# A change to a kernel

A Trainium2 kernel in Tile for eight cores. Each change is traced through the code before it is run; then its result is given, and at the end why.

## The inputs

From the reference program:

~~~python
D_MODEL = 1024
BATCH = 1
SEQ = 2048
DEPTH = 1
CHUNK = 64
N_META = 16
SSD_HEADS = 16
SSD_HEAD_DIM = 64
SSD_INNER = SSD_HEADS * SSD_HEAD_DIM
SSD_GROUPS = 4
SSD_STATE = 128
SSD_CONV = 4
S5_WIDTH = D_MODEL // 2
S5_GROUP = 16
S5_GROUPS = S5_WIDTH // S5_GROUP
S5_STATE = 64
D_FF = 4 * D_MODEL
EPS = 1e-6
XBC_WIDTH = SSD_INNER + 2 * SSD_GROUPS * SSD_STATE
IN_SPLITS = (SSD_INNER, SSD_INNER + XBC_WIDTH, SSD_INNER + XBC_WIDTH + SSD_HEADS,
             SSD_INNER + XBC_WIDTH + SSD_HEADS + S5_WIDTH)
IN_WIDTH = IN_SPLITS[-1] + 2 * D_MODEL
kernel_name = "hybrid_ssd_s5_gated_encoder"
~~~

The reference program's inputs, by name, type and shape, before any split over the cores:

~~~text
x: bfloat16 [1, 2048, 1024]
meta_tokens: bfloat16 [16, 1024]
w_in: bfloat16 [1, 1024, 5648]
conv_w: bfloat16 [1, 4, 2048]
conv_b: bfloat16 [1, 2048]
dt_bias: bfloat16 [1, 16]
ssd_a_log: bfloat16 [1, 16]
ssd_d: bfloat16 [1, 16]
ssd_norm_w: bfloat16 [1, 1024]
s5_a_re: bfloat16 [1, 32, 64]
s5_a_im: bfloat16 [1, 32, 64]
s5_log_step: bfloat16 [1, 32]
s5_b_re: bfloat16 [1, 32, 64, 16]
s5_b_im: bfloat16 [1, 32, 64, 16]
s5_c_re: bfloat16 [1, 32, 16, 64]
s5_c_im: bfloat16 [1, 32, 16, 64]
s5_d: bfloat16 [1, 512]
w_glu: bfloat16 [1, 512, 2048]
w_out: bfloat16 [1, 1024, 1024]
norm_mix_w: bfloat16 [1, 1024]
norm_mlp_w: bfloat16 [1, 1024]
w_ff_in: bfloat16 [1, 1024, 4096]
w_ff_out: bfloat16 [1, 4096, 1024]
final_norm_w: bfloat16 [1024]
~~~

## The kernel

This version passes the check below. Parts that the changes do not touch are left out, as marked.

~~~python
import numpy as np
import ml_dtypes
import concourse.bass as bass
import concourse.tile as tile
from concourse import mybir
from concourse.kernels.custom_comms.mesh import tile_mesh_alltoall_device
from concourse.libnrt import PhysicalAddress, get_dma_mask_from_physical, logical_to_physical_core_id
BF = mybir.dt.bfloat16
F32 = mybir.dt.float32
ACT = mybir.ActivationFunctionType
OP = mybir.AluOpType
ALL = ("core_a", "core_b", "hbm")
GROUPS = [list(range(8))]
EPS = 1e-6
PRE = 16
TOK = 256
W = PRE + TOK
NCH = 258
TWO_PI = 2.0 * np.pi
def input_shard_spec():
    return {
        "s5_a_re": (None, ALL, None),
        "s5_a_im": (None, ALL, None),
        "s5_log_step": (None, ALL),
        "s5_b_re": (None, ALL, None, None),
        "s5_b_im": (None, ALL, None, None),
        "s5_c_re": (None, ALL, None, None),
        "s5_c_im": (None, ALL, None, None),
        "s5_d": (None, ALL),
    }
def _bf(a):
    return np.asarray(a, dtype=np.float32).astype(ml_dtypes.bfloat16)
def kernel(tc, ins, outs):
    nc = tc.nc
    V, S, G, PE, SY = nc.vector, nc.scalar, nc.gpsimd, nc.tensor, nc.sync
# ... lines 36 to 44 left out
    pow_np = np.tile(np.concatenate([np.arange(9), np.arange(7, -1, -1)]).astype(np.float32), (128, 1))
# ... lines 46 to 49 left out
    NPK = pack_np.shape[1]
# ... lines 51 to 56 left out
    with contextlib.ExitStack() as es:
# ... lines 58 to 60 left out
        wk = es.enter_context(tc.sbuf_pool(name="wk", bufs=2))
# ... lines 62 to 69 left out
        cpk = cst.tile([128, NPK], BF, name="cpk")
        S.dma_start(out=cpk[:], in_=t_pack[:, :])
        ident, mask = cpk[:, 0:128], cpk[:, 128:512]
        zmask = cpk[:, 512:640].rearrange("p (b g c) -> p b g c", b=2, g=4)
        id2, pw = cpk[:, 640:704], cpk[:, 704:721]
        stg = ea.tile([90, 128], BF, name="stg")
        S.dma_start(out=stg[80:88, :], in_=ins["norm_mix_w"][0, :].rearrange("(m p) -> m p", p=128))
        S.dma_start(out=stg[0:64, :], in_=ins["conv_w"][0, :, :].rearrange("k (m p) -> (k m) p", p=128))
        S.dma_start(out=stg[64:80, :], in_=ins["conv_b"][0, :].rearrange("(m p) -> m p", p=128))
        G.dma_start(out=stg[88:89, :].rearrange("p (a b) -> p a b", b=16), in_=ins["dt_bias"][0:1, :].unsqueeze(1).to_broadcast([1, 8, 16]))
        G.dma_start(out=stg[89:90, :].rearrange("p (a b) -> p a b", b=16), in_=ins["ssd_a_log"][0:1, :].unsqueeze(1).to_broadcast([1, 8, 16]))
        epsv = cst.tile([128, 1], F32, name="epsv")
        V.memset(epsv[:], EPS)
        hpi = cst.tile([128, 1], F32, name="hpi")
        V.memset(hpi[:], float(np.pi / 2))
        LN_SET = "natural_log_exp_and_others"
        S.preload_act_table_set(LN_SET)
        xt = sb.tile([128, 2, 1024], BF, name="xt")
        for t in range(2):
            SY.dma_start(out=xt[:, t, :], in_=x[0, bass.ds(pid * 256 + t * 128, 128), :])
        xpre = ea.tile([32, 1024], BF, name="xpre", tag="xpre")
        prev = (pid + 7) % 8
        SY.dma_start(out=xpre[0:16, :], in_=x[0, bass.ds(prev * 256 + 240, 16), :])
        G.dma_start(out=xpre[16:32, :], in_=ins["meta_tokens"][:, :])
        first = cst.tile([32, 2], F32, name="first")
        SY.dma_start(out=first[:], in_=t_first[bass.ds(pid, 1), :, :].rearrange("o r c -> (o r) c"))
        stgb = ea.tile([31, 128], BF, name="stgb")
        G.dma_start(out=stgb[0:2, :], in_=ins["s5_a_re"][0, :, :].rearrange("(b g) n -> b (g n)", g=2))
        G.dma_start(out=stgb[2:4, :], in_=ins["s5_a_im"][0, :, :].rearrange("(b g) n -> b (g n)", g=2))
        G.dma_start(out=stgb[4:5, :].rearrange("p (j c) -> p j c", j=2), in_=ins["s5_d"][0:1, :].unsqueeze(1).to_broadcast([1, 2, 64]))
        G.dma_start(out=stgb[5:7, :].rearrange("p (j c) -> p j c", j=2),
                    in_=ins["s5_log_step"][0, :].rearrange("(b g) -> b g", g=2).unsqueeze(2).to_broadcast([2, 2, 64]),
                    allow_slow_non_contiguous=True)
        G.dma_start(out=stgb[7:15, :].rearrange("p (j c) -> p j c", j=2),
                    in_=ins["ssd_d"][0, :].rearrange("(i j) -> i j", j=2).unsqueeze(2).to_broadcast([8, 2, 64]),
                    allow_slow_non_contiguous=True)
        bst = cst.tile([128, 2, 2, 16], BF, name="bst")
        cs5 = cst.tile([64, 2, 2, 64], BF, name="cs5")
        w_in = ins["w_in"][0, :, :].rearrange("(k p) n -> p k n", p=128)
        def load_in(c0, n, name):
            t = wp.tile([128, 8, 528], BF, name=name, tag="w")
            SY.dma_start(out=t[:, :, 0:n], in_=w_in[:, :, c0:c0 + n])
            return t
# ... lines 113 to 122 left out
        pwm = pM.tile([128, 512], F32, name="pwm", tag="pm")
        def warm_up(n):
            for _ in range(n):
                PE.matmul(pwm[:, 0:472], ident, cpk[:, 0:472], start=True, stop=True)
        warm_up(9)
        ps = pT.tile([128, 90], BF, name="ps_stg", tag="tr")
        PE.transpose(ps[:], stg[:], ident[0:90, 0:90])
        warm_up(8)
        vec = cst.tile([128, 90], F32, name="vec")
        V.tensor_copy(vec[:], ps[:])
        convw = vec[:, 0:64].rearrange("p (k m) -> p k m", k=4)
        nmix = vec[:, 80:88]
        identf = cst.tile([128, 128], F32, name="identf")
        G.tensor_copy(identf[:], ident)
        def rms(src, P, tag):
            ss = wk.tile([128, 1], F32, name="ss", tag="ss" + tag)
            jk = wk.tile([128, 1024], BF, name="junk", tag="junk", bufs=1)
            S.activation(jk[0:P, :], src, ACT.Square, scale=1.0 / 32.0, accum_out=ss[0:P, :])
            rs = wk.tile([128, 1], F32, name="rs", tag="rs" + tag)
            S.activation(rs[0:P, :], ss[0:P, :], ACT.Ln, bias=epsv[0:P, :])
            S.activation(rs[0:P, :], rs[0:P, :], ACT.Exp, scale=-0.5)
            return rs
        xnT = ea.tile([128, 8, W], BF, name="xnT")
        nm3 = nmix.unsqueeze(2)
        rs0 = rms(xt[:, 0, :], 128, "a")
        jv = ea.tile([128, 1024], BF, name="jv", tag="hs")
        ss = wk.tile([128, 1], F32, name="ss", tag="ssv")
        V.scalar_tensor_tensor(jv[:], xt[:, 1, :], 1.0 / 1024.0, xt[:, 1, :], OP.mult, OP.mult, accum_out=ss[:])
        rs1 = wk.tile([128, 1], F32, name="rs", tag="rsv")
        S.activation(rs1[:], ss[:], ACT.Ln, bias=epsv[:])
        S.activation(rs1[:], rs1[:], ACT.Exp, scale=-0.5)
        rsp = rms(xpre[:], 32, "p")
        psts = []
        for t, rs in enumerate((rs0, rs1)):
            xn = wk.tile([128, 1024], BF, name="xn", tag="xn", bufs=2)
            V.tensor_scalar(xn[:], xt[:, t, :], rs[:], None, OP.mult)
            pst = pT.tile([128, 8, 128], BF, name="pst", tag="tr")
            for k in range(8):
                PE.transpose(pst[:, k, :], xn[:, 128 * k:128 * k + 128], ident)
            psts.append(pst)
        rsf = cst.tile([32, 1], F32, name="rsf")
        V.tensor_tensor(rsf[:], rsp[0:32, :], first[:, 0:1], OP.mult)
        pick = cst.tile([32, 16], BF, name="pick")
        V.tensor_scalar(pick[:], cpk[0:32, NPK - 16:NPK], rsf[:], None, OP.mult)
        for t, pst in enumerate(psts):
            o = PRE + 128 * t
            V.tensor_tensor(xnT[:, 0:5, o:o + 128], pst[:, 0:5, :], nm3[:, 0:5].to_broadcast([128, 5, 128]), OP.mult)
            for k in range(5, 8):
                S.activation(xnT[:, k, o:o + 128], pst[:, k, :], ACT.Copy, scale=nmix[:, k:k + 1])
        warm_up(2)
        ppf = pA.tile([128, 8, 16], F32, name="ppf", tag="pj")
        for k in range(8):
            PE.matmul(ppf[:, k, :], xpre[:, 128 * k:128 * k + 128], pick[:], start=True, stop=True)
        V.tensor_tensor(xnT[:, :, 0:PRE], ppf[:], nm3.to_broadcast([128, 8, PRE]), OP.mult)
        def proj(wt, c, M, n0=0, n=W):
            p = pA.tile([128, 512], F32, name="pj", tag="pj")
            for k in range(8):
                PE.matmul(p[0:M, 0:n], wt[:, k, c:c + M], xnT[:, k, n0:n0 + n], start=(k == 0), stop=(k == 7))
            return p
        av = cst.tile([16, 1], F32, name="av")
        S.activation(av[:], vec[0:16, 89:90], ACT.Exp)
        V.tensor_scalar(av[:], av[:], -1.0, None, OP.mult)
        dbias = vec[0:16, 88:89]
        pdt = proj(w_u, 0, 16)
        rows = ea.tile([80, W], F32, name="rows")
        G.memset(rows[:], 0.0)
        dx = ea.tile([16, W], F32, name="dx", tag="dx")
        V.tensor_scalar(dx[:], pdt[0:16, 0:W], dbias, None, OP.add)
        dab = ea.tile([16, W], F32, name="dab", tag="dab")
        V.scalar_tensor_tensor(dab[:], dx[:], -1.0, dx[:], OP.mult, OP.max)
        S.activation(dab[:], dab[:], ACT.Exp, scale=-1.0)
        S.activation(dab[:], dab[:], ACT.Ln, bias=1.0)
        dt = ea.tile([16, W], F32, name="dt", tag="dt")
        V.scalar_tensor_tensor(dt[:], dx[:], 0.0, dab[:], OP.max, OP.add)
        V.tensor_scalar(dt[:, 0:PRE], dt[:, 0:PRE], first[0:16, 1:2], None, OP.mult)
        da = ea.tile([16, W], F32, name="da", tag="da")
        V.tensor_scalar(da[:], dt[:], av[:], None, OP.mult)
        usend = ea.tile([64, 8, W], BF, name="usend", tag="us")
        urecv = ea.tile([64, 8, W], BF, name="urecv", tag="ur")
# ... lines 202 to 207 left out
        onesr = ea.tile([16, W], F32, name="onesr", tag="onesr")
        G.memset(onesr[:], 1.0)
        cs0 = ea.tile([16, W], F32, name="cs0", tag="cs0")
        V.tensor_tensor_scan(cs0[:], onesr[:], da[:], 0.0, OP.mult, OP.add)
        cs = ea.tile([16, W], F32, name="cs")
        V.tensor_scalar(cs[:], cs0[:], cs0[:, PRE - 1:PRE], None, OP.subtract)
        dram = es.enter_context(tc.tile_pool(name="dram", bufs=1, space=bass.MemoryType.DRAM))
        cs_d = dram.tile([16, TOK], F32, name="cs_d", addr_space="Local")
        SY.dma_start(out=cs_d[:, :], in_=cs[:, PRE:W])
        V.tensor_copy(rows[0:16, :], dt[:])
        V.tensor_scalar(rows[32:48, :], cs[:], -1.0, None, OP.mult)
        S.activation(rows[64:80, :], cs[:], ACT.Exp, bias=cs[:, W - 1:W], scale=-1.0)
        tokv = []
        for (off, P) in ((0, 16), (16, 128), (144, 128)):
            pv = pT.tile([128, 80], F32, name="pv", tag="tr")
            PE.transpose(pv[0:P, :], rows[:, off:off + P], identf[0:80, 0:80])
            tv = cst.tile([128, 80], F32, name=f"tv{off}")
            V.tensor_copy(tv[0:P, :], pv[0:P, :])
            tokv.append(tv)
        ecd = cst.tile([16, 1], F32, name="ecd")
        S.activation(ecd[:], cs[:, W - 1:W], ACT.Exp)
        onesf = cst.tile([16, 128], F32, name="onesf")
        G.memset(onesf[:], 1.0)
        ecb = cst.tile([16, 128], F32, name="ecb")
        V.tensor_scalar(ecb[:], onesf[:], ecd[:], None, OP.mult)
        pdec = pT.tile([128, 16], F32, name="pdec", tag="tr")
        PE.matmul(pdec[:], ecb[:], identf[0:16, 0:16], start=True, stop=True)
        wpre = cst.tile([16, 32], F32, name="wpre")
        S.activation(wpre[:, 0:16], tokv[0][0:16, 32:48], ACT.Exp)
        V.tensor_tensor(wpre[:, 0:16], wpre[:, 0:16], tokv[0][0:16, 0:16], OP.mult)
        V.tensor_tensor(wpre[:, 16:32], tokv[0][0:16, 64:80], tokv[0][0:16, 0:16], OP.mult)
        ps2 = pT.tile([128, 31], BF, name="ps_stgb", tag="tr")
        PE.transpose(ps2[:], stgb[:], ident[0:31, 0:31])
        vecb = cst.tile([128, 31], F32, name="vecb")
        V.tensor_copy(vecb[:], ps2[:])
        lre, lim, s5d, dskf = vecb[:, 0:2], vecb[:, 2:4], vecb[:, 4:5], vecb[:, 7:15]
        st5 = cst.tile([128, 2], F32, name="st5")
        S.activation(st5[:], vecb[:, 5:7], ACT.Exp)
        lr = cst.tile([128, 2], F32, name="lr")
        V.tensor_tensor(lr[:], lre, st5[:], OP.mult)
        th = cst.tile([128, 2], F32, name="th")
        V.scalar_tensor_tensor(th[:], lim, 1.0 / TWO_PI, st5[:], OP.mult, OP.mult)
        er = cst.tile([128, 2, 17], F32, name="er")
        ph = cst.tile([128, 2, 17], F32, name="ph")
        pwb = pw.unsqueeze(1).to_broadcast([128, 2, 17])
        V.tensor_tensor(er[:], lr[:].unsqueeze(2).to_broadcast([128, 2, 17]), pwb, OP.mult)
        S.activation(er[:], er[:], ACT.Exp)
        V.tensor_tensor(ph[:], th[:].unsqueeze(2).to_broadcast([128, 2, 17]), pwb, OP.mult)
        dgs = ea.tile([128, 12, 4, 128], BF, name="dgs", tag="dgs")
        for m in range(12):
            for k in range(4):
                (V if m < 8 else G).tensor_scalar(dgs[:, m, k, :], ident, convw[:, k, m:m + 1], None, OP.mult)
        raws = []
        for i in range(4):
            rw = ea.tile([128, W + 3], BF, name=f"raw{i}")
            V.memset(rw[:, 0:3], 0.0)
            raws.append(rw)
        ones5 = ea.tile([128, NCH], F32, name="ones5")
        V.memset(ones5[:], 1.0)
        K = ea.tile([128, 9, 64], BF, name="K")
        G.memset(K[:], 0.0)
        hs = ea.tile([128, 8, 128], BF, name="hs", tag="hs")
        G.memset(hs[:, 0, :], 0.0)
        onesb = cst.tile([128, 128], BF, name="onesb")
        G.memset(onesb[:], 1.0)
        nhalf = cst.tile([128, 1], F32, name="nhalf")
        G.memset(nhalf[:], -0.5)
# ... lines 275 to 277 left out
        def silu():
            (dst, raw, m) = silus.pop(0)
            acc = pA.tile([128, 512], F32, name="pj", tag="pj")
            for k in range(4):
                PE.matmul(acc[:, 0:W], dgs[:, m, k, :], raw[:, k:k + W], start=(k == 0), stop=(k == 3))
            S.activation(dst, acc[:, 0:W], ACT.Silu, bias=vec[:, 64 + m:65 + m])
        def convd(wt, c, m, dst):
            p = proj(wt, c, 128)
            raw = raws[m % 4]
            S.copy(raw[:, 3:W + 3], p[:, 0:W])
            silus.append((dst, raw, m))
            if len(silus) > 1:
                silu()
        xsT = ea.tile([128, 8, W], BF, name="xsT")
        BT = ea.tile([128, 4, W], BF, name="BT")
        CT = ea.tile([128, 4, TOK], BF, name="CT")
        def xs_conv(m):
            convd(w_x[m // 4], 128 * (m % 4), m, xsT[:, m, :])
        MAGIC = 12582912.0
        def turns(t, src):
            V.tensor_scalar(t, src, MAGIC, MAGIC, OP.add, OP.subtract)
            V.tensor_tensor(t, src, t, OP.subtract)
        def trig(c, t):
            V.tensor_scalar(t, t, -0.5, 0.5, OP.max, OP.min)
            V.scalar_tensor_tensor(c, t, -1.0, t, OP.mult, OP.max)
        def sins(c, s_, t):
            S.activation(c, c, ACT.Sin, bias=hpi[:], scale=-TWO_PI * (1.0 - 1e-7))
            S.activation(s_, t, ACT.Sin, scale=TWO_PI * (1.0 - 1e-7))
        cr = cst.tile([128, 2, 17], F32, name="cr")
        ci = cst.tile([128, 2, 17], F32, name="ci")
        phr = cst.tile([128, 2, 17], F32, name="phr")
        turns(phr[:], ph[:])
        trig(cr[:], phr[:])
        iot = ea.tile([128, NCH], F32, name="iot")
        V.tensor_tensor_scan(iot[:], ones5[:], ones5[:], 0.0, OP.mult, OP.add)
        phc = ea.tile([128, 2, NCH], F32, name="phc", tag="phc")
        for b in range(2):
            V.tensor_scalar(phc[:, b, :], iot[:], phr[:, b, 8:9], None, OP.mult)
        cosT = ea.tile([128, 2, NCH], F32, name="cosT")
        sinT = ea.tile([128, 2, NCH], F32, name="sinT")
# ... lines 318 to 320 left out
        u2 = ea.tile([128, 4, NCH], BF, name="u2", tag="xpre")
        for j in range(2):
            uv = urecv[:, 0, :].rearrange("p (c b j) -> p b c j", b=4, j=2)[:, :, :, j]
            G.tensor_copy(u2[64 * j:64 * j + 64, :, 0:34], uv)
            for b in range(4):
                uv = urecv[:, 1:8, PRE:W].rearrange("p r (c j) -> p r c j", j=8)[:, :, :, 2 * b + j]
                (V if b < 2 else G).tensor_copy(u2[64 * j:64 * j + 64, b, 34:NCH].rearrange("p (r c) -> p r c", r=7), uv)
        dsg = ea.tile([128, 8, 128], BF, name="dsg")
        for i in range(8):
            G.tensor_scalar(dsg[:, i, :], ident, dskf[:, i:i + 1], None, OP.mult)
        xs_conv(0)
        xs_conv(1)
        cu = ea.tile([128, 2, 2, 16], F32, name="cu")
        pc2 = pT.tile([128, 2, 64], BF, name="pc", tag="tr")
        for i in range(2):
            PE.transpose(pc2[:, i, :], cs5[:, i, :, :].rearrange("p j n -> p (j n)"), ident[0:64, 0:64])
        for i in range(2):
            pcv = pc2[:, i, :].rearrange("p (b g c) -> p b g c", b=2, g=2)
# ... lines 339 to 346 left out
        den = cst.tile([128, 2], F32, name="den")
        t2 = cst.tile([128, 2], F32, name="t2")
        nr = cst.tile([128, 2], F32, name="nr")
        fre = cst.tile([128, 2], F32, name="fre")
        fim = cst.tile([128, 2], F32, name="fim")
# ... lines 352 to 365 left out
        def cmul(ore, oim, are, aim, bre, bim, shape, nm, eng=V):
            ta = cst.tile(shape, F32, name="cm" + nm)
            eng.tensor_tensor(ore, are, bre, OP.mult)
            eng.tensor_tensor(ta[:], aim, bim, OP.mult)
            eng.tensor_tensor(ore, ore, ta[:], OP.subtract)
            eng.tensor_tensor(oim, are, bim, OP.mult)
            eng.tensor_tensor(ta[:], aim, bre, OP.mult)
            eng.tensor_tensor(oim, oim, ta[:], OP.add)
        bb = ea.tile([128, 2, 2, 16], F32, name="bb")
# ... lines 375 to 377 left out
        gk = ea.tile([128, 2, 2, 8, 16], F32, name="gk", tag="gk")
        ek = ea.tile([128, 2, 2, 9, 16], F32, name="ek")
        Gr = ea.tile([128, 2, 2, 8, 64], BF, name="Gr", tag="Gr")
        Ez = ea.tile([128, 2, 2, 9, 64], BF, name="Ez")
        zneg = cst.tile([128, 2, 4, 16], BF, name="zneg")
        G.tensor_scalar(zneg[:], zmask, -1.0, None, OP.mult)
        def spread(eng, dst, src, z, n):
            s4 = [128, n, 4, 16]
            eng.tensor_tensor(dst.rearrange("p t (g c) -> p t g c", g=4), src.unsqueeze(2).to_broadcast(s4),
                              z.unsqueeze(1).to_broadcast(s4), OP.mult)
        M2 = ea.tile([128, 2, 2, 4, 128], BF, name="M2", tag="M2")
        def s5_in(b):
            s4 = [128, 8, 16]
            cmul(gk[:, 0, b], gk[:, 1, b], cr[:, b, 9:17].unsqueeze(2).to_broadcast(s4), ci[:, b, 9:17].unsqueeze(2).to_broadcast(s4),
                 bb[:, 0, b].unsqueeze(1).to_broadcast(s4), bb[:, 1, b].unsqueeze(1).to_broadcast(s4), s4, f"g{b}")
            spread(G, Gr[:, 0, b], gk[:, 0, b], zmask[:, b], 8)
            spread(V, Gr[:, 1, b], gk[:, 1, b], zmask[:, b], 8)
        def s5_m2(b):
            pm2 = pT.tile([128, 8, 128], BF, name="pm2", tag="tr")
            for i in (1, 0):
                for jb in range(4):
                    PE.transpose(pm2[:, 4 * i + jb, :], Gr[:, i, b, 2 * jb:2 * jb + 2, :].rearrange("p j c -> p (j c)"), ident)
            S.copy(M2[:, :, b], pm2[:].rearrange("p (i j) m -> p i j m", i=2))
        def s5_out(b):
            s4 = [128, 9, 16]
            cmul(ek[:, 0, b], ek[:, 1, b], cr[:, b, 0:9].unsqueeze(2).to_broadcast(s4), ci[:, b, 0:9].unsqueeze(2).to_broadcast(s4),
                 cu[:, 0, b].unsqueeze(1).to_broadcast(s4), cu[:, 1, b].unsqueeze(1).to_broadcast(s4), s4, f"e{b}", G)
        def s5_ez(b):
            spread(G, Ez[:, 0, b], ek[:, 0, b], zmask[:, b], 9)
            spread(G, Ez[:, 1, b], ek[:, 1, b], zneg[:, b], 9)
        rot_p = []
        def s5_state(b):
            pv = []
            for i in range(2):
                p = pM.tile([128, 512], F32, name="pm", tag="pm")
                for jb in range(4):
                    PE.matmul(p[:, 0:NCH], M2[:, i, b, jb, :], u2[:, jb, :], start=(jb == 0), stop=(jb == 3))
                pv.append(p)
            rot_p.append(pv)
        def s5_rotate(b):
            pv = rot_p.pop(0)
            c_, s_ = cosT[:, b, :], sinT[:, b, :]
            def tmp(nm):
                slot = {"a1": "dt", "a2": "da", "a3": "onesr", "a4": "cs0", "g1": "dx", "g2": "dab"}[nm]
                return ea.tile([128, NCH], F32, name=nm, tag=slot)
# ... lines 423 to 443 left out
        xwp = ea.tile([16, 1024], BF, name="xwp", tag="xp")
        for i in range(3):
            xw.append(ea.tile([128, 1024], BF, name=f"xw{i}", tag=f"xw{i}"))
            Bt.append(ea.tile([128, 512], BF, name=f"Bt{i}"))
            if i:
                xdt[i] = ea.tile([128, 1024], BF, name=f"xd{i}", tag=f"xd{i}")
        pxs = {}
        def px_tr(i):
            off, P = offs[i]
            pxs[i] = px = pT.tile([128, 1024], BF, name="px", tag="tr")
            for m in range(8):
                PE.transpose(px[0:P, 128 * m:128 * m + 128], xsT[:, m, off:off + P], ident)
        def scaled(eng, dst, src, s):
            n = dst.shape[1] // 64
            eng.tensor_tensor(dst.rearrange("p (h c) -> p h c", h=n), src.rearrange("p (h c) -> p h c", h=n),
                              s.unsqueeze(2).to_broadcast([dst.shape[0], n, 64]), OP.mult)
# ... lines 460 to 464 left out
        Hs = ea.tile([128, 2, 2, NCH], BF, name="Hs", tag="phc")
        G.memset(Hs[:, :, :, 0:1], 0.0)
        xs_conv(7)
        for m in range(4):
# ... lines 469 to 471 left out
            if m == 1:
                px_tr(1)
                scaled(V, xdt[1][:], pxs[1][:], tokv[1][:, 0:16])
                scaled(G, xw[1][:, 0:512], xdt[1][:, 0:512], tokv[1][:, 64:72])
                scaled(V, xw[1][:, 512:1024], xdt[1][:, 512:1024], tokv[1][:, 72:80])
            if m == 2:
                px_tr(2)
                scaled(V, xdt[2][:], pxs[2][:], tokv[2][:, 0:16])
                scaled(G, xw[2][:, 0:512], xdt[2][:, 0:512], tokv[2][:, 64:72])
                scaled(V, xw[2][:, 512:1024], xdt[2][:, 512:1024], tokv[2][:, 72:80])
        s5_m2(1)
        bdup = ea.tile([128, 2, 2, 2, 64], BF, name="bdup")
# ... lines 484 to 491 left out
        for i in range(2):
            t = wp.tile([128, 8, TOK], F32, name=f"csb{i}", tag="w")
            SY.dma_start(out=t[:].rearrange("p h l -> p (h l)"),
                         in_=cs_d[8 * i:8 * i + 8, :].rearrange("h l -> (h l)").unsqueeze(0).to_broadcast([128, 8 * TOK]))
            csb.append(t)
        w_g += [load_in(3600 + 512 * i, 512, f"w_g{i}") for i in range(2, 4)]
        px_tr(0)
        scaled(V, xw[0][0:16, :], pxs[0][0:16, :], wpre[:, 16:32])
        scaled(V, xwp[:], pxs[0][0:16, :], wpre[:, 0:16])
        accs = {}
        def c_raw(m):
            p = proj(w_x[3], 128 * m, 128)
            S.copy(raws[m][:, 3:W + 3], p[:, 0:W])
            accs[m] = wk.tile([128, TOK], F32, name="acc", tag="acc", bufs=4)
            S.activation(accs[m][:], raws[m][:, PRE:PRE + TOK], ACT.Copy, scale=convw[:, 0, 12 + m:13 + m])
        def c_conv(ms):
            for k in range(1, 4):
                for m in ms:
                    V.scalar_tensor_tensor(accs[m][:], raws[m][:, PRE + k:PRE + k + TOK], convw[:, k, 12 + m:13 + m], accs[m][:], OP.mult, OP.add)
        def c_silu(m, acc):
            S.activation(CT[:, m, :], acc[:], ACT.Silu, bias=vec[:, 76 + m:77 + m])
        c_raw(0)
        pb12 = pM.tile([128, 1024], BF, name="pb", tag="pm")
        pb0 = pM.tile([128, 1024], BF, name="pb", tag="pm")
        for i, pb in ((1, pb12[:, 0:512]), (2, pb12[:, 512:1024]), (0, pb0[:, 0:512])):
            off, P = offs[i]
            for m in range(4):
                PE.transpose(pb[0:P, 128 * m:128 * m + 128], BT[:, m, off:off + P], ident)
            S.copy(Bt[i][0:P, :], pb[0:P, :])
        c_raw(1)
        ssend = ea.tile([128, 8, 132], BF, name="ssend")
        srecv = ea.tile([128, 8, 132], BF, name="srecv")
        V.tensor_copy(ssend[:, :, 128:132].bitcast(F32), pdec[:].rearrange("p (i j) -> p i j", j=2))
        for gg in range(2):
            p = pM.tile([128, 512], F32, name="pm", tag="pm")
            for g in (2 * gg, 2 * gg + 1):
                for n, i in enumerate((1, 2, 0)):
                    P = offs[i][1]
# ... lines 530 to 534 left out
        pstate = ea.tile([128, 1024], BF, name="pstate")
        for gg in range(2):
            p = pM.tile([128, 512], F32, name="pm", tag="pm")
            for g in (2 * gg, 2 * gg + 1):
                PE.matmul(p[:, 256 * (g % 2):256 * (g % 2) + 256], Bt[0][0:16, 128 * g:128 * g + 128], xwp[:, 256 * g:256 * g + 256],
                          start=True, stop=True)
            S.copy(pstate[:, 512 * gg:512 * gg + 512], p[:])
        c_raw(2)
# ... lines 543 to 545 left out
        sz = ea.tile([128, 8, TOK], BF, name="sz")
        def zproj(m):
            p = proj(w_z[m // 4], 128 * (m % 4), 128, PRE, TOK)
            S.activation(sz[:, m, :], p[:, 0:TOK], ACT.Silu)
        hprev = srecv[:, 0, 0:128].rearrange("p (j c) -> p j c", j=2)
        V.tensor_copy(hs[:, 1, :], srecv[:, 0, 0:128])
        for q in range(1, 7):
            hc = wk.tile([128, 2, 64], F32, name="hc", tag="hc", bufs=4)
# ... lines 554 to 558 left out
        hrecv = ea.tile([128, 8, 128], BF, name="hrecv")
        tile_mesh_alltoall_device(tc, hrecv[:], hs[:], replica_groups=GROUPS, stream="h")
        s5_ez(1)
        Hin = ea.tile([128, 1024], BF, name="Hin", tag="xw1")
        s5_state(1)
        s5_rotate(1)
        dmat = cst.tile([128, 64], F32, name="dmat")
        V.tensor_scalar(dmat[:], id2, s5d, None, OP.mult)
        for m in range(8):
            zproj(m)
            if m == 5:
                pk = pM.tile([128, 512], F32, name="pm", tag="pm")
# ... lines 571 to 582 left out
        c_conv((2, 3))
        for m, acc in accs.items():
            c_silu(m, acc)
        tg = ea.tile([128, 16, TOK], BF, name="tg", tag="dgs")
        wn2 = cst.tile([128, 8], F32, name="wn2")
        V.tensor_scalar(wn2[:], vecb[:, 15:23], 2.0, None, OP.mult)
        def gate_mm(m, n):
            p = pA.tile([128, 512], F32, name="pj", tag="pj")
            for i in range(n):
                for k in range(8):
                    PE.matmul(p[:, 256 * i:256 * i + 256], w_g[(m + i) // 4][:, k, 128 * ((m + i) % 4):128 * ((m + i) % 4) + 128],
                              xnT[:, k, PRE:W], start=(k == 0), stop=(k == 7))
            return p
        def gate_act(m, n, p):
            S.activation(tg[:, m:m + n, :], p[:, 0:256 * n].rearrange("p (i c) -> p i c", i=n), ACT.Tanh, scale=0.5)
        def gate_sc(m, n):
            if m >= 8:
                V.tensor_scalar(tg[:, m:m + n, :], tg[:, m:m + n, :], 1.0, None, OP.add)
            else:
                for i in range(m, m + n):
                    V.tensor_scalar(tg[:, i, :], tg[:, i, :], wn2[:, i:i + 1], wn2[:, i:i + 1], OP.mult, OP.add)
        Bm = sb.tile([128, 8, TOK], BF, name="Bm")
        yz = xsT
        scs, pairs, pend, ebs = {}, {}, {}, {}
        def ssd_sc(g):
            psc = pM.tile([128, 512], F32, name="pm", tag="pm")
            PE.matmul(psc[:, 0:256], BT[:, g, PRE:PRE + 128], CT[:, g, :], start=True, stop=True)
            PE.matmul(psc[:, 256:384], BT[:, g, PRE + 128:W], CT[:, g, 128:256], start=True, stop=True)
            scs[g] = wk.tile([128, 384], BF, name="sc", tag="sc", bufs=2)
            V.tensor_tensor(scs[g][:], psc[:, 0:384], mask, OP.mult)
        def ssd_ar(i):
            pend[i], ebs[i] = [], []
            for h in (2 * i, 2 * i + 1):
                ar = wk.tile([128, 384], F32, name="ar", tag="ar", bufs=3)
                cb = csb[h // 8][:, h % 8, :]
                V.tensor_scalar(ar[:, 0:256], cb, tokv[1][:, 32 + h:33 + h], 0.0, OP.add, OP.min)
                V.tensor_scalar(ar[:, 256:384], cb[:, 128:256], tokv[2][:, 32 + h:33 + h], 0.0, OP.add, OP.min)
                Dm = wk.tile([128, 384], BF, name="Dm", tag="Dm", bufs=4)
                S.activation(Dm[:], ar[:], ACT.Exp)
                pend[i].append(Dm)
            for h in (2 * i, 2 * i + 1):
                eb = wk.tile([128, TOK], BF, name="eb", tag="eb", bufs=4)
                S.activation(eb[:], csb[h // 8][:, h % 8, :], ACT.Exp)
                ebs[i].append(eb)
        def ssd_cse(i):
            pairs[i] = []
            for j in range(2):
                cse = wk.tile([128, TOK], BF, name="cse", tag="cse", bufs=4)
                G.tensor_tensor(cse[:], CT[:, i // 2, :], ebs[i][j][:], OP.mult)
                pairs[i].append(cse)
        def ssd_m(i):
            for j in range(2):
                Mm = wk.tile([128, 384], BF, name="Mm", tag="Mm", bufs=4)
                V.tensor_tensor(Mm[:], pend[i][j][:], scs[i // 2][:], OP.mult)
                pairs[i][j] = (Mm, pairs[i][j])
        def ssd_b(i):
            py = pM.tile([128, 512], F32, name="pm", tag="pm")
            PE.matmul(py[:, 0:256], dsg[:, i, :], xsT[:, i, PRE:W], start=True, stop=False)
            for j, (Mm, cse) in enumerate(pairs[i]):
                o = slice(64 * j, 64 * j + 64)
                hc64 = slice(64 * (2 * i + j), 64 * (2 * i + j) + 64)
                PE.matmul(py[o, 0:256], xdt[1][:, hc64], Mm[:, 0:256], start=False, stop=False)
                PE.matmul(py[o, 128:256], xdt[2][:, hc64], Mm[:, 256:384], start=False, stop=False)
                PE.matmul(py[o, 0:256], Hin[:, hc64], cse[:], start=False, stop=True)
            pys[i] = py
        sqs, pys = {}, {}
        def ssd_y(i):
            V.tensor_tensor(yz[:, i, PRE:W], pys[i][:, 0:256], sz[:, i, :], OP.mult)
        def ssd_sq(i):
            sqs[i] = sq = wk.tile([128, TOK], BF, name="sq", tag="sq", bufs=3)
            S.activation(sq[:], yz[:, i, PRE:W], ACT.Square)
            G.tensor_tensor(tg[:, i, :], tg[:, i, :], yz[:, i, PRE:W], OP.mult)
        def ssd_c(i):
            for t in range(2):
                for n in (i - 1, i):
                    PE.matmul(pss[:, i + t - 1:i + t], sqs[n][:, 128 * t:128 * t + 128], onesb[:, 0:1], start=(n < i), stop=(n == i))
        grs, gpr = {}, {}
        def group_power(g):
            ms = wk.tile([128, 2], F32, name="ms", tag="ms")
            V.tensor_scalar(ms[:], pss[:, 2 * g:2 * g + 2], 1.0 / 256.0, EPS, OP.mult, OP.add)
            grs[g] = wk.tile([128, 2], F32, name="grs", tag="grs")
            G.tensor_tensor(grs[g][:], ms[:], nhalf[:].to_broadcast([128, 2]), OP.pow)
        def group_spread(g):
            dgr = wk.tile([128, 2, 128], BF, name="dgr", tag="rsb")
            gpr[g] = pT.tile([128, 256], F32, name="prs", tag="tr")
            for t in range(2):
                V.tensor_scalar(dgr[:, t, :], ident, grs[g][:, t:t + 1], None, OP.mult)
                PE.matmul(gpr[g][:, 128 * t:128 * t + 128], onesb[:], dgr[:, t, :], start=True, stop=True)
        def group_apply(g):
            gs = slice(2 * g, 2 * g + 2)
            V.tensor_tensor(yag[:, gs, :], tg[:, gs, :], gpr[g][:].unsqueeze(1).to_broadcast([128, 2, TOK]), OP.mult)
        def glu_mm(m):
            p = pA.tile([128, 512], F32, name="pj", tag="pj")
            for i in range(2):
                for k in range(4):
                    PE.matmul(p[:, 256 * i:256 * i + 256], w_gl[i][:, k, 128 * m:128 * m + 128], yb[:, k, :],
                              start=(k == 0), stop=(k == 3))
            return p
        def glu_a(m):
            p = glu_mm(m)
            tgl = wk.tile([128, TOK], BF, name="tgl", tag="tgl")
            S.activation(tgl[:], p[:, 256:512], ACT.Tanh, scale=0.5)
            return p, tgl
        def glu_b(m, p, tgl):
            b1_ = wk.tile([128, TOK], BF, name="b1_", tag="b1_")
            V.scalar_tensor_tensor(b1_[:], tgl[:], 1.0, p[:, 0:256], OP.add, OP.mult)
            G.tensor_tensor(Bm[:, m, :], tg[:, 8 + m, :], b1_[:], OP.mult)
        mix = Bm
        def mixed(m):
            V.tensor_tensor(mix[:, m, :], yag[:, m, :], Bm[:, m, :], OP.add)
        hin_v = hrecv[:].rearrange("p r c -> p (r c)")
        G.tensor_tensor(Hin[:, 0:512], hin_v[:, 0:512], pstate[:, 0:512], OP.add)
        G.tensor_tensor(Hin[:, 512:1024], hin_v[:, 512:1024], pstate[:, 512:1024], OP.add)
        yag = ea.tile([128, 8, TOK], BF, name="yag", tag="M2")
        ysend = ea.tile([64, 8, TOK], BF, name="ysend", tag="us")
        yrecv = ea.tile([64, 8, TOK], BF, name="yrecv", tag="ur")
        ysv = ysend[:].rearrange("p q (c i) -> p (q c) i", i=8)
        def s5_y(a):
            p = pM.tile([128, 512], F32, name="pm", tag="pm")
            seq = []
            for b in range(a + 1):
                seq.append((K[:, 2 * (a - b):2 * (a - b) + 2, :], u2[:, b, :]))
            for b in range(2):
                for i in range(2):
                    seq.append((Ez[:, i, b, 2 * a + 1:2 * a + 3, :], Hs[:, b, i, :]))
            for n, (l, r) in enumerate(seq):
                PE.matmul(p[:, 0:NCH], l.rearrange("p t c -> p (t c)"), r, start=(n == 0), stop=(n == len(seq) - 1))
            for j in range(2):
                S.activation(ysv[:, :, 2 * a + j], p[64 * j:64 * j + 64, 2:NCH], ACT.Gelu_apprx_tanh)
# ... lines 712 to 715 left out
        tile_mesh_alltoall_device(tc, yrecv[:], ysend[:], replica_groups=GROUPS, stream="y")
        yb = ea.tile([128, 4, TOK], BF, name="yb", tag="xw2")
        p45 = gate_mm(4, 2)
        gate_act(0, 2, p01)
        gate_act(2, 2, p23)
        gate_act(4, 2, p45)
        ssd_sc(0)
        ssd_ar(0)
        ssd_cse(0)
        gate_sc(0, 2)
        ssd_m(0)
        ssd_ar(1)
        gate_sc(2, 2)
        p67 = gate_mm(6, 2)
        gate_act(6, 2, p67)
        wg = ins["w_glu"][0, :, :].rearrange("(k p) n -> p k n", p=128)
        w_gl = []
        for i in range(2):
            t = wp.tile([128, 4, 1056], BF, name=f"w_gl{i}", tag="w")
            SY.dma_start(out=t[:, :, 0:1024], in_=wg[:, :, 1024 * i:1024 * i + 1024])
            w_gl.append(t)
        wo = ins["w_out"][0, :, :].rearrange("(k p) n -> p k n", p=128)
        w_o = []
        for i in range(2):
            t = wp.tile([128, 8, 528], BF, name=f"w_o{i}", tag="w")
            SY.dma_start(out=t[:, :, 0:512], in_=wo[:, :, 512 * i:512 * i + 512])
            w_o.append(t)
        pss = pT.tile([128, 16], F32, name="pss", tag="tr")
        late = [lambda: gate_sc(4, 2), lambda: gate_sc(6, 2)]
        def fill_gate(m):
            gate_act(m, 1, gate_mm(m, 1))
            late.append(lambda: gate_sc(m, 1))
        def fill_glu(m):
            p, tgl = glu_a(m)
            late.append(lambda: glu_b(m, p, tgl))
        def run_late():
            now, late[:] = late[:], []
            for f in now:
                f()
        gts = {0: (8,), 1: (9,), 2: (10, 11), 3: (12,), 4: (13,), 5: (14,), 6: (15,)}
        gls = {4: (0,), 6: (1,), 7: (2, 3)}
        for i in range(8):
            if i > 0:
                ssd_y(i - 1)
            if i < 7:
                ssd_cse(i + 1)
                ssd_m(i + 1)
            if i > 0:
                ssd_sq(i - 1)
            if i in (4, 6):
                group_power(i // 2 - 2)
            now, late[:] = late[:], []
            if i < 6:
                if i % 2 == 0:
                    ssd_sc(i // 2 + 1)
                ssd_ar(i + 2)
            for f in now:
                f()
            if i in (5, 7):
                group_apply((i - 5) // 2)
            if i == 3:
                V.tensor_copy(yb[0:64], yrecv[:].rearrange("p (k j) t -> p k j t", j=2)[:, :, 0, :])
                V.tensor_copy(yb[64:128], yrecv[:].rearrange("p (k j) t -> p k j t", j=2)[:, :, 1, :])
            for m in gts.get(i, ()):
                fill_gate(m)
            for m in gls.get(i, ()):
                fill_glu(m)
            ssd_b(i)
            if i > 1 and i % 2 == 1:
                ssd_c(i - 2)
            if i in (4, 6):
                group_spread(i // 2 - 2)
        ssd_y(7)
        group_power(2)
        ssd_sq(7)
        run_late()
        fill_glu(4)
        group_spread(2)
        fill_glu(5)
        ssd_c(7)
        group_power(3)
        group_apply(2)
        for m in range(4):
            mixed(m)
        run_late()
        fill_glu(6)
        group_spread(3)
        group_apply(3)
        fill_glu(7)
        mixed(4)
        mixed(5)
        run_late()
        mixed(6)
        mixed(7)
        order.__exit__(None, None, None)
        ea_cm.__exit__(None, None, None)
        la = es.enter_context(tc.sbuf_pool(name="la", bufs=1, reuse_waits="tile"))
        hx = la.tile([128, 2, 1024], F32, name="hx")
        hnT = la.tile([128, 8, TOK], BF, name="hnT")
        rs2 = []
        for t in range(2):
            hb = wk.tile([128, 1024], BF, name="xn", tag="xn", bufs=2)
            po = [pA.tile([128, 512], F32, name="pj", tag="pj") for _ in range(2)]
# ... lines 819 to 827 left out
            pst = pT.tile([128, 8, 128], BF, name="pst", tag="tr")
            for k in range(8):
                PE.transpose(pst[:, k, :], hb[:, 128 * k:128 * k + 128], ident)
            for q in range(2):
                V.tensor_tensor(hnT[:, 4 * q:4 * q + 4, 128 * t:128 * t + 128], pst[:, 4 * q:4 * q + 4, :],
# ... lines 833 to 835 left out
        hid = la.tile([128, 32, TOK], BF, name="hid")
        fnw = la.tile([128, 1024], BF, name="fnw")
        G.dma_start(out=fnw[:], in_=ins["final_norm_w"][:].unsqueeze(0).to_broadcast([128, 1024]))
        w_fi, w_fo = [], []
        for c in range(8):
            t = wp.tile([128, 8, 528], BF, name=f"w_fi{c}", tag="w")
            SY.dma_start(out=t[:, :, 0:512], in_=wfi[:, :, 512 * c:512 * c + 512])
            w_fi.append(t)
        for c in range(8):
            if c >= 6:
                t = la.tile([128, 4, 1024], BF, name=f"w_fo{c}")
            else:
                t = wp.tile([128, 4, 1056], BF, name=f"w_fo{c}", tag="w")
            SY.dma_start(out=t[:, :, 0:1024], in_=wfo[:, 4 * c:4 * c + 4, :])
            w_fo.append(t)
        def sq_relu(dst, p, v):
            rl = wk.tile([128, 512], BF, name="rl", tag="rl")
            S.activation(rl[:], p, ACT.Relu)
            r = rl[:].rearrange("p (a b) -> p a b", a=v)
            V.tensor_tensor(dst, r, r, OP.mult)
        def ff1_half(c, t):
            p = pA.tile([128, 512], F32, name="pj", tag="pj")
            for m in range(4):
                for k in range(8):
                    PE.matmul(p[:, 128 * m:128 * m + 128], w_fi[c][:, k, 128 * m:128 * m + 128], hnT[:, k, 128 * t:128 * t + 128],
                              start=(k == 0), stop=(k == 7))
            sq_relu(hid[:, 4 * c:4 * c + 4, 128 * t:128 * t + 128], p[:], 4)
        def ff1(c):
            for mm in range(2):
                p = pA.tile([128, 512], F32, name="pj", tag="pj")
                for m2 in range(2):
                    for k in range(8):
                        cc = 256 * mm + 128 * m2
                        PE.matmul(p[:, 256 * m2:256 * m2 + 256], w_fi[c][:, k, cc:cc + 128], hnT[:, k, :], start=(k == 0), stop=(k == 7))
                sq_relu(hid[:, 4 * c + 2 * mm:4 * c + 2 * mm + 2, :], p[:], 2)
# ... lines 871 to 876 left out
        for t in range(2):
# ... lines 878 to 880 left out
            r2 = la.tile([128, 1], F32, name=f"rs2_{t}")
            V.tensor_tensor(r2[:], r[:], r[:], OP.mult)
            rs2.append(r2)
        for c in range(4, 8):
            ff1(c)
        fin = la.tile([128, 2, 1024], BF, name="fin")
        every = [la.tile([128, 8, 1024], BF, name=f"every{t}") for t in range(2)]
        outv = out[0, :, :].rearrange("(r t p) d -> p t r d", r=8, t=2)
        def gather(t):
            with tc.collective(replica_groups=GROUPS, shared_outs=[every[t][:]], sems=7, stream=f"o{t}") as cc:
                for arm in tc.SwitchCoreId([mybir.EngineType.Pool, mybir.EngineType.SP], n=128):
# ... lines 892 to 894 left out
                    if rank == 0:
                        cc.wait_entry_barrier(synchronizes=[every[t][:]])
                        SY.dma_start(out=outv[:, t, 0], in_=fin[:, t, :])
                        for r in range(1, 8):
                            cc.wait_inc(cc.sems[r - 1], masks[r].bit_count(), acquire=[every[t][:, r, :]])
                            SY.dma_start(out=outv[:, t, r], in_=every[t][:, r, :])
                    else:
                        dst = PhysicalAddress.from_phys(phys[0], node_id=arm.node_id_4)
                        cc.remote_dma(every[t][:, rank, :], fin[:, t, :], remote_sem=cc.sems[rank - 1], pid=dst.pnc,
                                      routing_id=dst.rid, dma_engine_mask=masks[rank])
        for t in range(2):
            acc = [pM.tile([128, 512], F32, name="pm", tag="pm") for f in range(2)]
            jk = wk.tile([128, 1024], BF, name="junk", tag="junk", bufs=1)
            parts = [(0, 0, 512), (1, 0, 512)] if t == 0 else [(0, 0, 512), (1, 0, 256), (1, 256, 512)]
            ss = la.tile([128, 4], F32, name=f"fss{t}")
            def part(n):
                (f, a, b) = parts[n]
                fs = slice(512 * f + a, 512 * f + b)
                V.scalar_tensor_tensor(hx[:, t, fs], acc[f][:, a:b], rs2[t][:], hx[:, t, fs], OP.mult, OP.add)
                S.activation(jk[:, fs], hx[:, t, fs], ACT.Square, scale=1.0 / 32.0, accum_out=ss[:, n:n + 1])
                V.tensor_tensor(hx[:, t, fs], hx[:, t, fs], fnw[:, fs], OP.mult)
                if n == len(parts) - 2:
                    if n == 0:
                        V.tensor_scalar(ss[:, 3:4], ss[:, 0:1], EPS, None, OP.add)
                    else:
                        V.scalar_tensor_tensor(ss[:, 3:4], ss[:, 0:1], EPS, ss[:, 1:2], OP.add, OP.add)
            npart = len(parts)
            order = [(k, n) for k in range(32) for n in range(npart)] if t == 0 else [(k, n) for n in range(npart) for k in range(32)]
            for (k, n) in order:
                (f, a, b) = parts[n]
                PE.matmul(acc[f][:, a:b], hid[:, k, 128 * t:128 * t + 128], w_fo[k // 4][:, k % 4, 512 * f + a:512 * f + b],
                          start=(k == 0), stop=(k == 31))
                if k == 31:
                    part(n)
            rs = la.tile([128, 1], F32, name=f"frs{t}")
            S.activation(rs[:], ss[:, npart - 1:npart], ACT.Ln, bias=ss[:, 3:4])
            S.activation(rs[:], rs[:], ACT.Exp, scale=-0.5)
            V.tensor_scalar(fin[:, t, 0:640], hx[:, t, 0:640], rs[:], None, OP.mult)
            S.activation(fin[:, t, 640:1024], hx[:, t, 640:1024], ACT.Copy, scale=rs[:])
            gather(t)
~~~

## The check

Each version is built for the chip and then run in the instruction-level simulator with its race detector on. The run must end, and the outputs must be finite and agree with the reference within bounds. A version can fail by a data race, a semaphore race, a deadlock, NaN or inf, wrong values, a read of memory that it has not written, or a refusal by the build. The simulator fills memory that was never written with NaN and refuses most reads of bytes that still belong to an earlier tile. Tile gives a tile its slot at its first write; tiles of one tag take their slots in the order in which the code first writes them, while other ready work may be reordered; a deadlock over slots is found when the kernel is built.

## Change 1, to the kernel above

~~~diff
--- before.py
+++ after.py
@@ -502,14 +502,14 @@
         def c_raw(m):
             p = proj(w_x[3], 128 * m, 128)
             S.copy(raws[m][:, 3:W + 3], p[:, 0:W])
-            accs[m] = wk.tile([128, TOK], F32, name="acc", tag="acc", bufs=4)
-            S.activation(accs[m][:], raws[m][:, PRE:PRE + TOK], ACT.Copy, scale=convw[:, 0, 12 + m:13 + m])
+            accs[m] = wk.tile([128, 384], F32, name="acc", tag="ar", bufs=4)[:, 0:TOK]
+            S.activation(accs[m], raws[m][:, PRE:PRE + TOK], ACT.Copy, scale=convw[:, 0, 12 + m:13 + m])
         def c_conv(ms):
             for k in range(1, 4):
                 for m in ms:
-                    V.scalar_tensor_tensor(accs[m][:], raws[m][:, PRE + k:PRE + k + TOK], convw[:, k, 12 + m:13 + m], accs[m][:], OP.mult, OP.add)
+                    V.scalar_tensor_tensor(accs[m], raws[m][:, PRE + k:PRE + k + TOK], convw[:, k, 12 + m:13 + m], accs[m], OP.mult, OP.add)
         def c_silu(m, acc):
-            S.activation(CT[:, m, :], acc[:], ACT.Silu, bias=vec[:, 76 + m:77 + m])
+            S.activation(CT[:, m, :], acc, ACT.Silu, bias=vec[:, 76 + m:77 + m])
         c_raw(0)
         pb12 = pM.tile([128, 1024], BF, name="pb", tag="pm")
         pb0 = pM.tile([128, 1024], BF, name="pb", tag="pm")
@@ -611,15 +611,19 @@
             scs[g] = wk.tile([128, 384], BF, name="sc", tag="sc", bufs=2)
             V.tensor_tensor(scs[g][:], psc[:, 0:384], mask, OP.mult)
         def ssd_ar(i):
-            pend[i], ebs[i] = [], []
+            pend[i] = []
             for h in (2 * i, 2 * i + 1):
-                ar = wk.tile([128, 384], F32, name="ar", tag="ar", bufs=3)
+                ar = wk.tile([128, 384], F32, name="ar", tag="ar", bufs=4)
                 cb = csb[h // 8][:, h % 8, :]
                 V.tensor_scalar(ar[:, 0:256], cb, tokv[1][:, 32 + h:33 + h], 0.0, OP.add, OP.min)
                 V.tensor_scalar(ar[:, 256:384], cb[:, 128:256], tokv[2][:, 32 + h:33 + h], 0.0, OP.add, OP.min)
+                pend[i].append(ar)
+        def ssd_exp(i):
+            ebs[i] = []
+            for j in range(2):
                 Dm = wk.tile([128, 384], BF, name="Dm", tag="Dm", bufs=4)
-                S.activation(Dm[:], ar[:], ACT.Exp)
-                pend[i].append(Dm)
+                S.activation(Dm[:], pend[i][j][:], ACT.Exp)
+                pend[i][j] = Dm
             for h in (2 * i, 2 * i + 1):
                 eb = wk.tile([128, TOK], BF, name="eb", tag="eb", bufs=4)
                 S.activation(eb[:], csb[h // 8][:, h % 8, :], ACT.Exp)
@@ -656,18 +660,20 @@
             for t in range(2):
                 for n in (i - 1, i):
                     PE.matmul(pss[:, i + t - 1:i + t], sqs[n][:, 128 * t:128 * t + 128], onesb[:, 0:1], start=(n < i), stop=(n == i))
-        grs, gpr = {}, {}
+        grs, gpr, dgs_ = {}, {}, {}
         def group_power(g):
             ms = wk.tile([128, 2], F32, name="ms", tag="ms")
             V.tensor_scalar(ms[:], pss[:, 2 * g:2 * g + 2], 1.0 / 256.0, EPS, OP.mult, OP.add)
             grs[g] = wk.tile([128, 2], F32, name="grs", tag="grs")
             G.tensor_tensor(grs[g][:], ms[:], nhalf[:].to_broadcast([128, 2]), OP.pow)
+        def group_diag(g):
+            dgs_[g] = wk.tile([128, 2, 128], BF, name="dgr", tag="rsb")
+            for t in range(2):
+                V.tensor_scalar(dgs_[g][:, t, :], ident, grs[g][:, t:t + 1], None, OP.mult)
         def group_spread(g):
-            dgr = wk.tile([128, 2, 128], BF, name="dgr", tag="rsb")
             gpr[g] = pT.tile([128, 256], F32, name="prs", tag="tr")
             for t in range(2):
-                V.tensor_scalar(dgr[:, t, :], ident, grs[g][:, t:t + 1], None, OP.mult)
-                PE.matmul(gpr[g][:, 128 * t:128 * t + 128], onesb[:], dgr[:, t, :], start=True, stop=True)
+                PE.matmul(gpr[g][:, 128 * t:128 * t + 128], onesb[:], dgs_[g][:, t, :], start=True, stop=True)
         def group_apply(g):
             gs = slice(2 * g, 2 * g + 2)
             V.tensor_tensor(yag[:, gs, :], tg[:, gs, :], gpr[g][:].unsqueeze(1).to_broadcast([128, 2, TOK]), OP.mult)
@@ -686,7 +692,7 @@
         def glu_b(m, p, tgl):
             b1_ = wk.tile([128, TOK], BF, name="b1_", tag="b1_")
             V.scalar_tensor_tensor(b1_[:], tgl[:], 1.0, p[:, 0:256], OP.add, OP.mult)
-            G.tensor_tensor(Bm[:, m, :], tg[:, 8 + m, :], b1_[:], OP.mult)
+            (V if m == 7 else G).tensor_tensor(Bm[:, m, :], tg[:, 8 + m, :], b1_[:], OP.mult)
         mix = Bm
         def mixed(m):
             V.tensor_tensor(mix[:, m, :], yag[:, m, :], Bm[:, m, :], OP.add)
@@ -719,12 +725,14 @@
         gate_act(0, 2, p01)
         gate_act(2, 2, p23)
         gate_act(4, 2, p45)
+        ssd_ar(0)
+        ssd_ar(1)
+        ssd_exp(0)
         ssd_sc(0)
-        ssd_ar(0)
         ssd_cse(0)
         gate_sc(0, 2)
         ssd_m(0)
-        ssd_ar(1)
+        ssd_exp(1)
         gate_sc(2, 2)
         p67 = gate_mm(6, 2)
         gate_act(6, 2, p67)
@@ -760,19 +768,22 @@
             if i < 7:
                 ssd_cse(i + 1)
                 ssd_m(i + 1)
+            if i in (4, 6):
+                group_power(i // 2 - 2)
             if i > 0:
                 ssd_sq(i - 1)
-            if i in (4, 6):
-                group_power(i // 2 - 2)
             now, late[:] = late[:], []
             if i < 6:
                 if i % 2 == 0:
                     ssd_sc(i // 2 + 1)
                 ssd_ar(i + 2)
+                ssd_exp(i + 2)
+            if i in (5, 7):
+                group_diag((i - 5) // 2)
             for f in now:
                 f()
-            if i in (5, 7):
-                group_apply((i - 5) // 2)
+            if i == 6:
+                group_apply(0)
             if i == 3:
                 V.tensor_copy(yb[0:64], yrecv[:].rearrange("p (k j) t -> p k j t", j=2)[:, :, 0, :])
                 V.tensor_copy(yb[64:128], yrecv[:].rearrange("p (k j) t -> p k j t", j=2)[:, :, 1, :])
@@ -780,28 +791,32 @@
                 fill_gate(m)
             for m in gls.get(i, ()):
                 fill_glu(m)
+            if i in (5, 7):
+                group_spread((i - 5) // 2)
             ssd_b(i)
             if i > 1 and i % 2 == 1:
                 ssd_c(i - 2)
-            if i in (4, 6):
-                group_spread(i // 2 - 2)
         ssd_y(7)
         group_power(2)
         ssd_sq(7)
         run_late()
         fill_glu(4)
+        ssd_c(7)
+        group_diag(2)
+        group_power(3)
+        group_apply(1)
+        fill_glu(5)
         group_spread(2)
-        fill_glu(5)
-        ssd_c(7)
-        group_power(3)
+        run_late()
+        group_diag(3)
         group_apply(2)
+        fill_glu(6)
+        group_spread(3)
         for m in range(4):
             mixed(m)
-        run_late()
-        fill_glu(6)
-        group_spread(3)
+        fill_glu(7)
+        late.pop(0)()
         group_apply(3)
-        fill_glu(7)
         mixed(4)
         mixed(5)
         run_late()
~~~

### Trace

1. Hunks in order.
 - c_raw, c_conv, c_silu: `acc` leaves tag "acc" for tag "ar" at [128,384] F32, and `accs[m]` becomes the slice 0:TOK.
 - ssd_ar: "ar" goes from 3 to 4 buffers. The Exp work (Dm, eb) moves into `ssd_exp`.
 - group_spread: the diagonal build moves to `group_diag`, held in `dgs_[g]`, tag "rsb".
 - glu_b: the last multiply is on V for m = 7.
 - Prologue: ssd_ar(0), ssd_ar(1), ssd_exp(0), ssd_sc(0), and later ssd_exp(1).
 - Loop: group_power goes before ssd_sq. group_diag is at i = 5, 7, group_apply(0) at i = 6, and group_spread(0), (1) at i = 5, 7 before ssd_b.
 - Tail: diag, power, apply, spread, mixed and the late calls are reordered, with a `late.pop(0)()`.

2. Space in wk. Removed: 4 x 1024 B for "acc". Added: one more "ar" slot of 1536 B. The net is 2560 B less per partition, so space does not grow.

3. Does tag "ar" hold the accumulators correctly? The printed calls are c_raw(0), (1), (2), and the loop `for m, acc in accs.items()` covers the rest. The fourth c_raw sits in left-out lines. Four tiles fill four slots. Every accessor (the Copy, the c_conv updates, c_silu) is written before ssd_ar(0). The first ar tile, h = 0, takes the slot of accs[0] after c_silu(0, ...) has read it. c_silu needs only its accumulator, vec and CT, so nothing in it waits on a tile of ssd_ar. Both requests state bufs=4 and one shape, so the tag is consistent.

4. Is dropping the tile handle a danger, since `accs[m]` keeps only a slice? Releases are generated per tile from its recorded accessors. The kernel shows that Python references do not decide the matter: `scs` keeps every group's tile in a dictionary while tag "sc" has two buffers for four groups. The slice names the same tensor, so each access through it is recorded. `accs[m]` as an operand is [128,256] F32 in SBUF, legal for both S and V.

5. ar slots by hand. ssd_ar(0) takes slots 0 and 1, ssd_ar(1) takes 2 and 3, both before any Exp. With three buffers the fourth tile would wait on an Exp written later; with four it fits. ssd_exp(0) frees 0 and 1, and ssd_exp(1) frees 2 and 3. At i = 0, ssd_ar(2) takes 0 and 1, then ssd_exp(2) reads them. At i = 5, ssd_ar(7) and ssd_exp(7) follow each other the same way. No wait points forward.

6. Is ar written in full before the Exp reads 384 columns? `ar[:, 0:256]` and `ar[:, 256:384]` cover everything, so leftover accumulator bytes cannot be read.

7. Does ssd_m get Dm or ar? ssd_exp writes `pend[i][j] = Dm`. ssd_m(0) comes after ssd_exp(0). ssd_m(1) at i = 0 comes after the prologue's ssd_exp(1). ssd_m(i+1) at i = 3 reads pend[4], whose ssd_exp(4) ran at i = 2. At i = 6, pend[7] was made at i = 5. Dm has 4 buffers: exp(0) and exp(1) fill them, ssd_m(0) lies between, ssd_m(1) precedes ssd_exp(2), and exp(2) reuses the first pair. eb behaves alike: ssd_cse(0) frees the first pair before exp(2).

8. ssd_sc(0) now follows ssd_exp(0) but still precedes ssd_m(0), which reads `scs[0]`. ssd_cse(0) needs CT and ebs[0], both written.

9. pss columns. ssd_c(1) at i = 3 writes 0:2, ssd_c(3) at i = 5 writes 2:4, ssd_c(5) at i = 7 writes 4:6, and ssd_c(7) in the tail writes 6:8. group_power(0) at i = 4, (1) at i = 6, (2) after the loop and (3) after ssd_c(7) each read finished columns. Each start=True clears the bits of the whole bank, but every two-matmul column closes before the next opens, and the Trainium skill's PSUM page says only bits are cleared, not data. Readers on V and writers on PE in this bank are serialized by Tile's bank tracking.

10. sq has 3 buffers. At i = 3, sqs 0, 1 and 2 are live and ssd_c(1) follows. In the tail, ssd_sq(7) takes the slot of sqs[4], freed by ssd_c(5) at i = 7. Moving ssd_c(7) earlier only helps.

11. The "tr" slots are the tightest place. pT's buffer count is left out; in the passing kernel above pss is still live while prs tiles are written, so at least two exist. pss holds one until group_power(3). Take exactly two: prs must be one at a time.
 - spread(0) at i = 5, apply(0) at i = 6, spread(1) at i = 7, apply(1) in the tail.
 - spread(2) is after apply(1), apply(2) precedes spread(3), then apply(3).
 Each spread's matmul follows the previous reader in program order, so the PE never waits on a V instruction queued behind its own dependants.

12. Could spread(1) ahead of ssd_b(7) form a cycle? It needs diag(1) on V (i = 7), grs[1] on G (i = 6), pss columns 2:4 from ssd_c(3) (PE, i = 5) and apply(0) on V (i = 6). All are earlier; apply(0) needs tg 0, 1 from ssd_sq and prs 0 from i = 5. No link reaches ssd_b(7).

13. Small tags, two buffers by the pool default. grs: g = 2 reuses g = 0, last read by diag(0) at i = 5; g = 3 reuses g = 1, last read by diag(1) at i = 7. rsb: diag(2) waits on spread(0), diag(3) on spread(1). ms is read at once by G's pow. Each diag(g) precedes its spread(g): (0) and (1) within i = 5 and 7, (2) before fill_glu(5), (3) before fill_glu(6). The name `dgs_` does not collide with `dgs`.

14. Late list in the tail. The loop leaves b(2), b(3), which the first run_late takes. Then fill_glu(4), fill_glu(5) and run_late run b(4), b(5). fill_glu(6) and fill_glu(7) give [b6, b7]; pop(0) runs b6, and the final run_late runs b7. At most two p and two tgl are live, as tgl's two buffers need. gate_sc(15) was queued at i = 6 and run at i = 7, before b7 reads tg[:, 15].

15. Inputs of mixed. mixed(0..3) needs yag 0:4 from apply(0) and apply(1), and Bm 0:4 from b0..b3: written. mixed(4), (5): apply(2), b4, b5. mixed(6), (7): apply(3) and b6, b7 before. The yag slice of each group is written once, after ssd_sq has multiplied yz into tg.

16. The V form of glu_b for m = 7 reads two bf16 SBUF tiles starting at partition 0 and writes bf16 SBUF, a legal tensor_tensor. Its b1_ input from the V instruction before gets its wait from Tile.

17. Weighing: no fault was found. The riskiest new access is prs of group 1 in the single free "tr" slot, closed by `group_apply(0)` at i = 6; next is the shared ar tag, closed by c_silu before ssd_ar(0) and bufs=4. The unseen accs lines and pool counts leave a small residue. The forecast is a pass.

Verdict before the run: it passes the check (chance of passing: 92 in 100).

### Result

The version passed the check.

## Why change 1 passed

A near version produced NaN or inf:

~~~text
concourse.bass_interp.WorkerFailure: Worker process crashed during simulation: 1 (exit code 1), 2 (exit code 1), 3 (exit code 1), 4 (exit code 1), 5 (exit code 1), 6 (exit code 1), 7 (exit code 1), 8 (exit code 1)
Worker 1 raised bass_rust.NonfiniteError: dt.float32@csb0_831_set:[[2048, 128], [1, 256]]_acted has 6640 nonfinite elements, 20.263671875%
(The other workers' errors are in this exception's `raised`, and on stderr.)
~~~

From that version to this one (the hunks that bear on the fault; 3 others are left out):

~~~diff
--- before.py
+++ after.py
@@ -612,11 +612,17 @@
             V.tensor_tensor(scs[g][:], psc[:, 0:384], mask, OP.mult)
         def ssd_ar(i):
-            pend[i], ebs[i] = [], []
+            pend[i] = []
             for h in (2 * i, 2 * i + 1):
+                ar = wk.tile([128, 384], F32, name="ar", tag="ar", bufs=4)
                 cb = csb[h // 8][:, h % 8, :]
+                V.tensor_scalar(ar[:, 0:256], cb, tokv[1][:, 32 + h:33 + h], 0.0, OP.add, OP.min)
+                V.tensor_scalar(ar[:, 256:384], cb[:, 128:256], tokv[2][:, 32 + h:33 + h], 0.0, OP.add, OP.min)
+                pend[i].append(ar)
+        def ssd_exp(i):
+            ebs[i] = []
+            for j in range(2):
                 Dm = wk.tile([128, 384], BF, name="Dm", tag="Dm", bufs=4)
-                S.activation(Dm[:, 0:256], cb, ACT.Exp, bias=tokv[1][:, 32 + h:33 + h])
-                S.activation(Dm[:, 256:384], cb[:, 128:256], ACT.Exp, bias=tokv[2][:, 32 + h:33 + h])
-                pend[i].append(Dm)
+                S.activation(Dm[:], pend[i][j][:], ACT.Exp)
+                pend[i][j] = Dm
             for h in (2 * i, 2 * i + 1):
                 eb = wk.tile([128, TOK], BF, name="eb", tag="eb", bufs=4)
@@ -632,5 +638,5 @@
             for j in range(2):
                 Mm = wk.tile([128, 384], BF, name="Mm", tag="Mm", bufs=4)
-                V.scalar_tensor_tensor(Mm[:], pend[i][j][:], 1.0, scs[i // 2][:], OP.min, OP.mult)
+                V.tensor_tensor(Mm[:], pend[i][j][:], scs[i // 2][:], OP.mult)
                 pairs[i][j] = (Mm, pairs[i][j])
         def ssd_b(i):
~~~

The easiest place to break is the Exp that builds `Dm`. `csb` holds running sums of `dt` times a negative `av`, so they fall with the token. `tokv` columns 32 to 47 hold the same sums negated. Where the query token precedes the key token, the difference is positive and can be large, and `mask` removes those entries only afterwards, in `scs`.

Change 1 splits this work over `ssd_ar` and `ssd_exp`, but `ar` still passes `0.0, OP.add, OP.min` on V before `S.activation(Dm[:], pend[i][j][:], ACT.Exp)`. Every exponent is at most 0, so Exp is at most 1.

The near version ran `S.activation(Dm[:, 0:256], cb, ACT.Exp, bias=...)` on the raw difference and clamped only later, with `1.0, ... OP.min` in `ssd_m`. The message names `csb0`, 128 by 256, `_acted`, with 6640 of 32768 elements nonfinite (20.26%). That fits the first Exp form, likely for head 0. The check fails a version for NaN or inf, and the message shows that the simulator stops at the activation that makes them, so a later minimum does not help. Whether that minimum would give right values on a chip was not run.

The four `ar` slots also hold: `c_silu` reads every `acc` before `ssd_ar(0)`, and `ssd_exp(0)` frees the first pair.

The trace in hindsight. The outcome was right, but the reasons are incomplete: no step mentions the clamp or overflow in Exp, the risk the near run exposes. Steps 5 to 7 come closest, fixing slot order, full coverage of `ar` and the hand-over through `pend`; step 17 ranked `prs` of group 1 riskiest instead. Recounted: 4 x 1024 - 1536 = 2560 bytes freed; two `ar` tiles per call fill four slots after two calls; `ssd_c` columns end at 0:2, 2:4, 4:6, 6:8. Step 3 rested on the left-out fourth `c_raw`, and step 11 on an inferred `pT` count of at least two. The pass settles both doubts for the build and simulator: no slot deadlock and no stale read arose.

To carry over. When an edit moves or splits the Exp of a masked decay matrix, check that the exponent is still clamped to at most 0 before the activation, since a minimum or mask after it does not keep inf from arising on the way.
